# A change to a kernel

A Trainium2 kernel in raw Bass for eight cores. Each change is traced through the code before it is run; then its result is given, and at the end why.

## The inputs

From the reference program:

~~~python
D_MODEL = 1024
BATCH = 8
SEQ = 2048
DEPTH = 4
DEC_BATCH = 128
DEC_SEQ = 1
PAST_LEN = 16384
W_A = D_MODEL
W_B = D_MODEL
W_C = 2 * D_MODEL
POOL_WINDOWS = (2, 4, 8, 16)
POOL_GROUPS = 4
POOL_GW = W_A // POOL_GROUPS
POOL_CTX = 15
SGU_GROUPS = 4
SGU_GW = W_B // SGU_GROUPS
CHUNK = 128
CONV_WIDTH = 3
CONV_CTX = CONV_WIDTH - 1
N_MEM = 256
XA_HEADS = 4
XA_HD = D_MODEL // XA_HEADS
EPS = 1e-6
def setup_inputs(seed: int = 0) -> dict:
    key = jax.random.key(seed)
    ks = jax.random.split(key, 26)
    n_even = (DEPTH + 1) // 2
    n_odd = DEPTH // 2
    def nrm(k, shape, scale=1.0):
        return jax.random.normal(k, shape, jnp.float32) * scale
    return {
        "x_prompt": nrm(ks[0], (BATCH, SEQ, D_MODEL)),
        "x_sample": nrm(ks[1], (DEC_BATCH, DEC_SEQ, D_MODEL)),
        "mem_prompt": nrm(ks[2], (BATCH, N_MEM, D_MODEL)),
        "state_pool": nrm(ks[3], (n_even, DEC_BATCH, POOL_CTX, W_A)),
        "state_conv": nrm(ks[4], (n_odd, DEC_BATCH, CONV_CTX, W_C)),
        "cache_mem_k": nrm(ks[5], (DEPTH, DEC_BATCH, N_MEM, XA_HEADS, XA_HD)),
        "cache_mem_v": nrm(ks[6], (DEPTH, DEC_BATCH, N_MEM, XA_HEADS, XA_HD)),
        "norm_mix_g": 1.0 + nrm(ks[7], (DEPTH, D_MODEL), 0.05),
        "norm_xattn_g": 1.0 + nrm(ks[8], (DEPTH, D_MODEL), 0.05),
        "norm_mem_g": 1.0 + nrm(ks[9], (DEPTH, D_MODEL), 0.05),
        "w_in_ab": nrm(ks[10], (n_even, D_MODEL, 2 * W_A + 3 * W_B), D_MODEL ** -0.5),
        "pool_maps": nrm(ks[11], (n_even, POOL_GROUPS, POOL_GW, POOL_GW), POOL_GW ** -0.5),
        "pool_scale": 0.5 + nrm(ks[12], (n_even, W_A), 0.05),
        "sgu_w": nrm(ks[13], (n_even, SGU_GROUPS, CHUNK, CHUNK), CHUNK ** -0.5),
        "sgu_b": 1.0 + nrm(ks[14], (n_even, SGU_GROUPS, CHUNK), 0.1),
        "sgu_g": 1.0 + nrm(ks[15], (n_even, W_B), 0.05),
        "w_out_ab": nrm(ks[16], (n_even, W_A + W_B, D_MODEL), (W_A + W_B) ** -0.5),
        "w_in_c": nrm(ks[17], (n_odd, D_MODEL, 4 * W_C), D_MODEL ** -0.5),
        "conv_w": nrm(ks[18], (n_odd, CONV_WIDTH, W_C), CONV_WIDTH ** -0.5),
        "w_out_c": nrm(ks[19], (n_odd, W_C, D_MODEL), W_C ** -0.5),
        "w_q": nrm(ks[20], (DEPTH, D_MODEL, D_MODEL), D_MODEL ** -0.5),
        "w_k": nrm(ks[21], (DEPTH, D_MODEL, D_MODEL), D_MODEL ** -0.5),
        "w_v": nrm(ks[22], (DEPTH, D_MODEL, D_MODEL), D_MODEL ** -0.5),
        "w_o": nrm(ks[23], (DEPTH, D_MODEL, D_MODEL), D_MODEL ** -0.5),
        "norm_final_g": 1.0 + nrm(ks[24], (D_MODEL,), 0.05),
    }
~~~

## The kernel

This version passes the check below. Parts that the changes do not touch are left out, as marked.

~~~python
from contextlib import ExitStack
import numpy as np
import concourse.bass as bass
import concourse.mybir as mybir
from concourse.bass_utils import run_bass_kernel_spmd
F32 = mybir.dt.float32
BF16 = mybir.dt.bfloat16
I32 = mybir.dt.int32
AF = mybir.ActivationFunctionType
ALU = mybir.AluOpType
AX = mybir.AxisListType
NCORES = 8
D = 1024
SEQ = 2048
NS = 16
NT = SEQ + NS
DEPTH = 4
EPS = 1e-6
BLK = [(0, 512), (512, 512), (1024, 512), (1536, 512), (2048, NS)]
MBLK = [(0, 416), (416, 416), (832, 416), (1248, 416), (1664, 400)]
POOL_W = (2, 4, 8, 16)
NW = 6
NKV = 6
class Tally:
    def __init__(self, sem, step=1):
        self.sem, self.step = sem, step
        self.count, self.now, self.known = 0, {}, None
    def inc(self, *key):
        self.count += self.step
        self.now[key] = self.count
        return self.sem, self.step
    def at(self, *key):
        return self.sem, (1 if self.known is None else self.known[key])
    def settle(self):
        self.known, self.now, self.count = self.now, {}, 0
class Dry:
    def __getattr__(self, name):
        return self.call
    def call(self, *args, **kw):
        return self
def weight_order():
    cols = lambda name, i, r0, c0: (name, i, r0, 8, c0, 256)
    for i in range(DEPTH):
        j = i // 2
        if i % 2 == 0:
            kv = lambda q: (cols("w_k", i, 0, q * 256), cols("w_v", i, 0, q * 256))
            for g in (3, 2, 1, 0):
# ... lines 48 to 50 left out
                yield cols("w_in_ab", j, 0, D + g * 256)
            yield from kv(0)
            yield "pool_maps", 4 * j, 0, 2, 0, 256
            yield from kv(1)
            for q in range(4):
                yield cols("w_out_ab", j, 0, q * 256)
            for q in range(4):
                yield cols("w_in_ab", j, 0, 3 * D + q * 256)
            yield from kv(2)
            yield from kv(3)
            for q in range(4):
                yield cols("w_in_ab", j, 0, 4 * D + q * 256)
                yield cols("w_in_ab", j, 0, 2 * D + q * 256)
            for q in range(4):
# ... lines 65 to 78 left out
W_ORDER = list(weight_order())
def build_program():
    nc = bass.Bass("TRN2", target_bir_lowering=False)
    def din(name, shape):
        return nc.dram_tensor(name, list(shape), F32, kind="ExternalInput").ap()
    def dout(name, shape):
        return nc.dram_tensor(name, list(shape), F32, kind="ExternalOutput").ap()
# ... lines 86 to 98 left out
    with ExitStack() as st:
        def sb(name, shape, dt):
            return st.enter_context(nc.sbuf_tensor(name, list(shape), dt))
        def tally(name, step=1):
            t = Tally(st.enter_context(nc.semaphore(name)), step)
            tallies.append(t)
            return t
        tallies = []
        MM = tally("mm_done")
        AC = tally("act_done")
        DV = tally("dve_done")
        PO = tally("pool_done")
        WL = [tally("w_slot%d" % s, 16) for s in range(NW)]
        KL = [tally("kv_slot%d" % s, 16) for s in range(NKV)]
        XL = [tally("x_load%d" % s, 16) for s in range(5)]
        GL = tally("gains_load", 16)
        ML = tally("mem_load", 16)
        MC = [tally("mem_chunk%d" % s, 16) for s in range(4)]
        TL = tally("sgu_w_load", 16)
        CL = tally("sgu_w00_load", 16)
        SL = tally("sgu_g_load", 16)
        BL = tally("sgu_b_load", 16)
        PL = tally("state_load", 16)
        CP = tally("state_copied", 16)
        STO = tally("store_small", 16)
        STK = [tally("store_kv%d" % s, 16) for s in range(4)]
        STY = [tally("store_y%d" % s, 16) for s in range(2)]
        XP = sb("XP", [128, 8, NT], F32)
        H = sb("H", [128, 8, NT], BF16)
        YA = sb("YA", [128, 8, NT], BF16)
        WB = sb("WB", [128, NW, 2048], BF16)
        TT = sb("TT", [128, 3, 2080], F32)
        TB = sb("TB", [128, 2, NT], BF16)
        KT = sb("KT", [128, 8, 256], BF16)
        VM = sb("VM", [128, 2, 1024], BF16)
        GV = sb("GV", [128, 216], F32)
        RS = sb("RS", [128, 512], F32)
        RSS = sb("RSS", [128, NS], F32)
        RSM = sb("RSM", [128, 256], F32)
# ... lines 138 to 140 left out
        INVT = sb("INVT", [128, 4, 16], F32)
        IOT = sb("IOT", [128, 16], I32)
        WT = sb("WT", [128, 2, 4, 128], BF16)
        WSC = sb("WSC", [16, 8], F32)
        DG = sb("DG", [16, 8, 16], BF16)
        XAS = sb("XAS", [128, 8, NS], F32)
        XAL = sb("XAL", [128, 8, 15], F32)
        CSUM = sb("CSUM", [128, 8, NS], F32)
        SM1 = sb("SM1", [128, 16], F32)
        SM2 = sb("SM2", [128, 16], F32)
        SCX = sb("SCX", [128, 16, 2, NS], F32)
        CXL = sb("CXL", [128, 2, 16], F32)
        CXS = sb("CXS", [128, 16, NS], F32)
        ES = sb("ES", [128, 2, 64], BF16)
        MX = sb("MX", [128, 2, 4], F32)
        DEN = sb("DEN", [128, 2, 4], F32)
        MX64 = sb("MX64", [64, 1], F32)
        DEN64 = sb("DEN64", [64, 1], F32)
        VST = sb("VST", [128, 2], F32)
        EPSC = sb("EPSC", [128, 1], F32)
        PSA = st.enter_context(nc.psum_tensor("PSA", [128, 8, 512], F32))
        T0, T1, T2 = TT[:, 0, :], TT[:, 1, :], TT[:, 2, :]
        BUF = [T0, T1, T2]
        GVT = TT[:, 1, 0:1024]
        BS8 = TT[:, 1, 1024:2048].rearrange("p (c t) -> p c t", c=8)
        YAf = YA[:].rearrange("p a b -> p (a b)").bitcast(F32)
        MEMT = YAf[:, 0:2048].rearrange("p (k m) -> p k m", k=8)
        MSQ = YA[:].rearrange("p a b -> p (a b)")[:, 4096:6144].rearrange("p (k m) -> p k m", k=8)
        WST = YAf[:, 3072:4096].rearrange("p (j g t) -> p j g t", j=2, g=4)
        SPT = T2[:, 0:1920].rearrange("p (c s r) -> p c s r", c=8, s=NS)
        NSV = T0[0:16, 1040:2064]
        SCXf = SCX[:].rearrange("p f r s -> p (f r s)")
        SS, E64, P64 = SCXf[:, 0:128], SCXf[0:64, 128:384], SCXf[0:64, 384:512].bitcast(BF16)
        JK = TT[:, 0, :].bitcast(BF16)[:, 2080:3104].rearrange("p (a b) -> p a b", a=2)
        EE = TB[:, 0, 0:2048].rearrange("p (u k m) -> p u k m", u=2, k=4)
        PT = TB[:, 1, 0:2048].rearrange("p (u a t) -> p u a t", u=2, a=2)
        KV = [TT[:, k // 2, :].bitcast(BF16)[:, (k % 2) * 2048:(k % 2) * 2048 + 2048] for k in range(NKV)]
        def pool_order():
            return [6, 7, 4, 5, 2, 3, 0, 1]
        def keys(n):
            return KV[n % NKV].rearrange("p (c m) -> p c m", c=8)
        def values(n):
            return KV[n % NKV].rearrange("p (a c) -> p a c", a=2)
        def mnt(i):
            flat = TB[:, 0, 0:2048] if i % 2 else TT[:, 2, :].bitcast(BF16)[:, 0:2048]
            return flat.rearrange("p (k m) -> p k m", k=8)
        def mslot(i, n):
            row = TB[:, 1, :].bitcast(F32) if i % 2 else T2[:, 1024:2048]
            return row[:, (n % 4) * 256:(n % 4) * 256 + 256]
        def gcol(c):
            return GV[:, c:c + 1]
        def two(x):
            return x.rearrange("p (a b) -> p a b", a=2)
        def e1_cfg(ti):
            t0, m = (ti * 128, 128) if ti < 16 else (2048, NS)
            par = ti % 2
            return t0, m, par, ((4, 5) if par == 0 else (0, 1)), ((6, 7) if par == 0 else (2, 3))
        def unit(u):
            return (u // 4, u % 4) if u < 8 else (2 + u % 2, (u - 8) // 2)
        def beside(u):
            h, b = unit(u + 4)
            return [(2 * h + dcc, b) for dcc in range(2)]
        def values_of(u):
            return {12: range(0, 4), 13: range(4, 6), 14: range(6, 9), 15: range(9, 11), 17: (11,), 18: (12,),
                    20: (13,), 21: (14,), 23: (15,)}.get(u, ())
        GRP = {}
        WUSE = {}
        def tensor_engine(pe):
# ... lines 209 to 211 left out
            def own(b, t, *key):
                if b in held:
                    pe.wait_ge(*held[b][0].at(*held[b][1]))
                held[b] = (t, key)
            def acc(t, *key):
                b = ring["b"] % ring["n"]
                if b == ring["kept"]:
                    b = (b + 1) % ring["n"]
                ring["b"] = (b + 1) % ring["n"]
                own(b, t, *key)
                return b
            def weights(*src):
                n = wn["n"]
                wn["n"] += 1
                assert W_ORDER[n] == src
                a, c = src[3], src[5]
                pe.wait_ge(*WL[n % NW].at(n))
                return n, WB[:, n % NW, 0:a * c].rearrange("p (a b) -> p a b", a=a)
            def wcols(wd, r0, nk, c0, ncol):
                return weights(*wd, r0, nk, c0, ncol)
            def proj(w, col0, nk, src, t, name, blks=range(5), fresh=None, table=BLK, order=None,
                     gate=None):
                n, wv = w
# ... lines 235 to 249 left out
            def sums(nn, bi, b=None):
                t0, m = BLK[bi]
                if b is None:
                    b = acc(AC, "ln", nn, bi)
                else:
                    own(b, AC, "ln", nn, bi)
                GRP["ss", nn, bi] = b
                pe.wait_ge(*AC.at("sq", nn, bi))
                for kc in range(8):
                    ins = pe.matmul(PSA[:, b, 0:m], lhsT=onesb[:], rhs=H[:, kc, t0:t0 + m],
                                    start=(kc == 0), stop=(kc == 7))
                ins.then_inc(*MM.inc("ss", nn, bi))
            def out_proj(wd, r0, name, order, early):
                for pr in range(4):
                    w = wcols(wd, r0, 8, pr * 256, 256)
                    for jj in range(2):
                        first = pr == 0 and jj == 0
                        if first:
                            pe.wait_ge(*DV.at(*early))
                        proj(w, jj * 128, 8, YA, DV, ("x", *name, pr * 2 + jj), table=MBLK,
                             order=order if first else None, gate=DV.at("y", *name) if first else None)
            def out_group(name, nn, bi, fc, w, bs, early=None):
                wn, wv = w
                if early:
# ... lines 274 to 291 left out
            def out_blocks(wd, r0, name, nn, early):
                w = []
                bs = None
                for bi in range(4):
                    if bi == 3:
                        bs = acc(DV, "xs", *name)
                        GRP["xs", *name] = bs
                        ring["kept"] = bs
                    for fc in range(8):
                        if bi == 0 and fc % 2 == 0:
                            w.append(wcols(wd, r0, 8, fc * 128, 256))
                        out_group(name, nn, bi, fc, w[fc // 2], bs, early if bi == 0 and fc == 0 else None)
            def memory_sums():
                b = acc(AC, "mln")
                GRP["mss"] = b
                pe.wait_ge(*AC.at("msq"))
                for kc in range(8):
                    ins = pe.matmul(PSA[:, b, 0:256], lhsT=onesb[:], rhs=MSQ[:, kc, :], start=(kc == 0), stop=(kc == 7))
                ins.then_inc(*MM.inc("mss"))
            def memory_kv(i, q):
                MN = mnt(i)
                if i % 2 == 0 and q >= 2:
                    ring["b"] = 0 if q == 2 else 6
                n, wv = wcols(("w_k", i), 0, 8, q * 256, 256)
                if q == 0:
                    pe.wait_ge(*DV.at("mnt", i, 7))
                for jj in range(2):
                    b = acc(AC, "kv", i, q * 4 + jj)
                    GRP["kv", i, q * 4 + jj] = b
                    for kc in range(8):
                        ins = pe.matmul(PSA[:, b, 0:256], lhsT=wv[:, kc, jj * 128:(jj + 1) * 128], rhs=MN[:, kc, :],
                                        start=(kc == 0), stop=(kc == 7))
                    ins.then_inc(*MM.inc("kv", i, q * 4 + jj))
                WUSE[n] = ("kv", i, q * 4 + 1)
                n, wv = wcols(("w_v", i), 0, 8, q * 256, 256)
                for a in range(2):
                    b = acc(AC, "kv", i, q * 4 + 2 + a)
                    GRP["kv", i, q * 4 + 2 + a] = b
                    for kc in range(8):
                        ins = pe.matmul(PSA[:, b, 0:256], lhsT=MN[:, kc, a * 128:(a + 1) * 128], rhs=wv[:, kc, :],
                                        start=(kc == 0), stop=(kc == 7))
                    ins.then_inc(*MM.inc("kv", i, q * 4 + 2 + a))
                WUSE[n] = ("kv", i, q * 4 + 3)
            def even_layer(i):
                j = i // 2
                wab = ("w_in_ab", j)
                def grouped(g):
                    pm = weights("pool_maps", 4 * j + g, 0, 2, 0, 256)
                    pe.wait_ge(*DV.at("pooled", j, g * 2 + 1))
                    for jj in range(2):
                        proj(pm, jj * 128, 2, TB, DV, ("ya", j, g * 2 + jj), table=MBLK)
# ... lines 343 to 366 left out
                        memory_sums()
                memory_kv(i, 0)
                grouped(0)
                memory_kv(i, 1)
                out_proj(("w_out_ab", j), 0, (i, 0), [2, 3, 4, 5, 6, 7, 0, 1], ("ya", j, 3, 4))
                wvs = [wcols(wab, 0, 8, 3 * D + q * 256, 256) for q in range(4)]
                def v_tile(ti):
                    t0, m, par, vb, mb = e1_cfg(ti)
                    for b in vb:
                        own(b, DV, *(("nsv", j) if ti == 16 else ("vn", j, ti)))
                    for q in range(4):
                        for kc in range(8):
                            ins = pe.matmul(PSA[0:m, vb[q // 2], (q % 2) * 256:(q % 2) * 256 + 256],
                                            lhsT=H[:, kc, t0:t0 + m], rhs=wvs[q][1][:, kc, :],
                                            start=(kc == 0), stop=(kc == 7))
                    ins.then_inc(*MM.inc("v", j, ti))
                    for q in range(4):
                        WUSE[wvs[q][0]] = ("v", j, ti)
                def mix_tile(ti):
                    t0, m, par, vb, mb = e1_cfg(ti)
                    vn = TB[0:m, par, 0:1024]
                    if ti == 0:
                        pe.wait_ge(*PO.at("wt"))
                    if ti == 16:
                        own(mb[0], DV, "mixs", j, 7)
                        pe.wait_ge(*DV.at("dg"))
                        pe.wait_ge(*DV.at("vn", j, ti))
                        for cc in range(8):
                            ins = pe.matmul(PSA[:, mb[0], cc * 16:(cc + 1) * 16], lhsT=vn[:, cc * 128:(cc + 1) * 128],
                                            rhs=DG[:, j * 4 + cc // 2, :], start=True, stop=True)
                    else:
                        for b in mb:
                            own(b, DV, "mix", j, ti)
                        pe.wait_ge(*DV.at("vn", j, ti))
                        for cc in range(8):
                            ins = pe.matmul(PSA[:, mb[cc // 4], (cc % 4) * 128:(cc % 4) * 128 + 128],
                                            lhsT=vn[:, cc * 128:(cc + 1) * 128], rhs=WT[:, j, cc // 2, :],
                                            start=True, stop=True)
                    ins.then_inc(*MM.inc("mix", j, ti))
                v_tile(0)
                memory_kv(i, 2)
                for ti in range(1, 17):
                    v_tile(ti)
                    mix_tile(ti - 1)
                memory_kv(i, 3)
                mix_tile(16)
                for pr in range(4):
                    wg = wcols(wab, 0, 8, 4 * D + pr * 256, 256)
# ... lines 415 to 458 left out
                def queries(dc, bi):
                    proj(wq[dc // 2], (dc % 2) * 128, 8, H, AC, ("q", i, dc), [bi], nn if dc == 0 else None)
# ... lines 461 to 473 left out
                def turn(u):
                    b = acc(AC, "pt", i, u)
                    GRP["t", i, u] = b
                    pe.wait_ge(*DV.at("en", i, u))
                    for k in range(4):
                        for mt in range(2):
                            ins = pe.transpose(out=PSA[:, b, :].bitcast(BF16)[:, mt * 512 + k * 128:mt * 512 + k * 128 + 128],
                                               in_=EE[:, u % 2, k, mt * 128:(mt + 1) * 128], identity=identb[:])
                    ins.then_inc(*MM.inc("t", i, u))
                def mixed(u):
                    h = unit(u)[0]
                    pe.wait_ge(*AC.at("pt", i, u))
                    for dcc in range(2):
                        b = acc(DV, "o", i, u, dcc)
                        GRP["pv", i, u, dcc] = b
                        for mt in range(2):
                            ins = pe.matmul(PSA[:, b, :], lhsT=VM[:, mt, (2 * h + dcc) * 128:(2 * h + dcc + 1) * 128],
                                            rhs=PT[:, u % 2, mt, :], start=(mt == 0), stop=(mt == 1))
                        ins.then_inc(*MM.inc("pv", i, u, dcc))
                def sample_scores(s):
                    n = i * 32 + s
                    pe.wait_ge(*KL[n % NKV].at(n))
                    kt = keys(n)
                    for mt in range(2):
                        for h in range(4):
                            c = mt * 64 + s * 4 + h
                            for dcc in range(2):
                                ins = pe.matmul(PSA[:, 7, c:c + 1], lhsT=kt[:, 2 * h + dcc, mt * 128:(mt + 1) * 128],
                                                rhs=YA[:, 2 * h + dcc, 2048 + s:2049 + s],
                                                start=(dcc == 0), stop=(dcc == 1))
                    ins.then_inc(*MM.inc("kv_use", n))
# ... lines 505 to 591 left out
            def final():
                sums(8, 3)
                sums(8, 4)
            pe.wait_ge(*PO.at("identb"))
            for i in range(DEPTH):
                if i % 2 == 0:
# ... lines 598 to 602 left out
        def scalar_engine(act):
            def rstd(nn, bi):
                rs, n = (RSS[:], NS) if bi == 4 else (RS[:], 512)
                act.wait_ge(*MM.at("ss", nn, bi))
                if 0 < bi < 4:
                    act.wait_ge(*DV.at("h", nn, bi - 1, 7))
                act.activation(out=rs, in_=PSA[:, GRP["ss", nn, bi], 0:n], func=AF.Ln, bias=EPSC[:, 0:1],
                               scale=1.0 / D).then_inc(*AC.inc("ln", nn, bi))
                act.wait_ge(*AC.at("ln", nn, bi))
                act.activation(out=rs, in_=rs, func=AF.Exp, scale=-0.5).then_inc(*AC.inc("rs", nn, bi))
            def square(nn, bi, fc):
                t0, n = BLK[bi]
                act.activation(out=H[:, fc, t0:t0 + n], in_=XP[:, fc, t0:t0 + n],
                               func=AF.Square).then_inc(*AC.inc("sq", nn, bi, fc))
                if fc == 7:
                    AC.now["sq", nn, bi] = AC.count
            def out_group(name, nn, bi, fc):
                act.wait_ge(*DV.at("x", *name, fc, bi))
                square(nn, bi, fc)
                if fc == 1 and bi:
                    rstd(nn, bi - 1)
            def out_last(name, nn):
                act.wait_ge(*DV.at("xs", *name))
                act.activation(out=H[:, :, 2048:2064], in_=XP[:, :, 2048:2064],
                               func=AF.Square).then_inc(*AC.inc("sq", nn, 4))
                rstd(nn, 3)
                rstd(nn, 4)
            def out_blocks(name, nn):
                for bi in range(4):
                    for fc in range(8):
                        out_group(name, nn, bi, fc)
                out_last(name, nn)
            def memory_sums():
                act.wait_ge(*ML.at(0))
                act.activation(out=MSQ, in_=MEMT, func=AF.Square).then_inc(*AC.inc("msq"))
                act.wait_ge(*MM.at("mss"))
                act.activation(out=RSM[:], in_=PSA[:, GRP["mss"], 0:256], func=AF.Ln, bias=EPSC[:, 0:1],
                               scale=1.0 / D).then_inc(*AC.inc("mln"))
                act.wait_ge(*AC.at("mln"))
                act.activation(out=RSM[:], in_=RSM[:], func=AF.Exp, scale=-0.5).then_inc(*AC.inc("mrs"))
            def memory_kv(i, q):
                for k in range(4):
                    n = q * 4 + k
                    b = GRP["kv", i, n]
                    act.wait_ge(*MM.at("kv", i, n))
                    if q:
                        act.wait_ge(*STK[n % 4].at(i, n - 4))
                        act.wait_ge(*DV.at("kvc", i, n - 4))
                    act.activation(out=mslot(i, n), in_=PSA[:, b, 0:256], func=AF.Copy).then_inc(*AC.inc("kv", i, n))
            def even_layer(i):
                j = i // 2
# ... lines 654 to 667 left out
                def gates(cc, bi):
                    t0, n = MBLK[bi]
                    b = GRP[("ga", j, cc), bi]
                    act.wait_ge(*MM.at("ga", j, cc, bi))
                    act.activation(out=YA[:, cc, t0:t0 + n], in_=PSA[:, b, 0:n],
                                   func=AF.Silu).then_inc(*AC.inc("ga", j, cc, bi))
                def first_norm(bi):
                    act.wait_ge(*XL[bi].at(0))
                    for fc in range(8):
                        square(0, bi, fc)
                    rstd(0, bi)
# ... lines 679 to 681 left out
                for k, cc in enumerate(pool_order()):
                    if k:
# ... lines 684 to 686 left out
                        if i == 0 and k == 2:
                            act.wait_ge(*PO.at("wt"))
                        for bi in range(5):
                            gates(cc, bi)
                        if i == 0 and k == 1:
                            memory_sums()
                        if k == 7:
                            memory_kv(i, 0)
                            memory_kv(i, 1)
                        continue
                    for bi in range(5):
                        if i == 0 and bi < 4:
# ... lines 699 to 701 left out
                for ti in range(17):
# ... lines 703 to 710 left out
                                   scale=1.0 / D).then_inc(*AC.inc("vln", j, ti))
                    act.wait_ge(*AC.at("vln", j, ti))
                    act.activation(out=vst, in_=vst, func=AF.Exp, scale=-0.5).then_inc(*AC.inc("vrs", j, ti))
                    if ti in (0, 16):
                        memory_kv(i, 2 if ti == 0 else 3)
                for pr in range(4):
                    for jj in range(2):
                        cc = pr * 2 + jj
# ... lines 719 to 759 left out
            def attention(i):
                nxt = 2 * i + 2
                def queries(dc, bi):
                    t0, n = BLK[bi]
                    b = GRP[("q", i, dc), bi]
                    act.wait_ge(*MM.at("q", i, dc, bi))
                    act.activation(out=YA[:, dc, t0:t0 + n], in_=PSA[:, b, 0:n], func=AF.Copy,
                                   scale=-0.0625).then_inc(*AC.inc("q", i, dc, bi))
                def exps(u):
                    if u >= 2:
                        act.wait_ge(*MM.at("t", i, u - 2))
                    for k in range(4):
                        b = GRP["s", i, u, k // 2]
                        act.wait_ge(*DV.at("mx", i, u, k // 2))
                        act.activation(out=EE[:, u % 2, k, :], in_=PSA[:, b, (k % 2) * 256:(k % 2) * 256 + 256],
                                       func=AF.Exp, scale=-1.0, bias=MX[:, u % 2, k:k + 1],
                                       accum_out=DEN[:, u % 2, k:k + 1]).then_inc(*AC.inc("ex", i, u, k))
                def turned(u):
                    b = GRP["t", i, u]
                    act.wait_ge(*MM.at("t", i, u))
                    if u >= 2:
                        act.wait_ge(*MM.at("pv", i, u - 2, 1))
                    act.activation(out=PT[:, u % 2], in_=two(PSA[:, b, :].bitcast(BF16)),
                                   func=AF.Copy).then_inc(*AC.inc("pt", i, u))
# ... lines 784 to 816 left out
                out_last((i, 2), nxt)
            act.wait_ge(*PO.at("epsc"))
            for i in range(DEPTH):
                if i % 2 == 0:
# ... lines 821 to 824 left out
        def vector_engine(dve):
            def gain_base(nn):
                return 112 if nn == 8 else (nn // 2) * 8 + (nn % 2) * 32
            def normed(nn, bi, kc0, kc1):
                t0, n = BLK[bi]
                rs = RSS[:] if bi == 4 else RS[:]
                if kc0 == 0:
                    dve.wait_ge(*AC.at("rs", nn, bi))
                for kc in range(kc0, kc1):
                    out = XP[:, kc, t0:t0 + n] if nn == 8 else H[:, kc, t0:t0 + n]
                    dve.scalar_tensor_tensor(out=out, in0=XP[:, kc, t0:t0 + n], scalar=gcol(gain_base(nn) + kc),
                                             in1=rs, op0=ALU.mult, op1=ALU.mult).then_inc(*DV.inc("h", nn, bi, kc))
            def out_group(name, nn, bi, fc):
                t0, n = BLK[bi]
                b = GRP[("x", *name, fc), bi]
                dve.wait_ge(*MM.at("x", *name, fc, bi))
                dve.tensor_tensor(out=XP[:, fc, t0:t0 + n], in0=PSA[:, b, 0:n], in1=XP[:, fc, t0:t0 + n],
                                  op=ALU.add).then_inc(*DV.inc("x", *name, fc, bi))
                if 2 <= fc <= 5 and bi:
                    normed(nn, bi - 1, 2 * fc - 4, 2 * fc - 2)
            def out_last(name, nn):
                dve.wait_ge(*MM.at("xs", *name))
                dve.tensor_tensor(out=XP[:, :, 2048:2064],
                                  in0=PSA[:, GRP["xs", *name], 0:128].rearrange("p (c s) -> p c s", c=8),
                                  in1=XP[:, :, 2048:2064], op=ALU.add).then_inc(*DV.inc("xs", *name))
                normed(nn, 3, 0, 8)
                normed(nn, 4, 0, 8)
            def out_blocks(name, nn):
                for bi in range(4):
                    for fc in range(8):
                        out_group(name, nn, bi, fc)
                out_last(name, nn)
            def residual(name):
                for fc in range(8):
                    for bi, (t0, n) in enumerate(MBLK):
                        b = GRP[("x", *name, fc), bi]
                        dve.wait_ge(*MM.at("x", *name, fc, bi))
                        dve.tensor_tensor(out=XP[:, fc, t0:t0 + n], in0=PSA[:, b, 0:n], in1=XP[:, fc, t0:t0 + n],
                                          op=ALU.add).then_inc(*DV.inc("x", *name, fc, bi))
            def setup():
                dve.wait_ge(*PO.at("iota"))
                dve.tensor_copy(out=SM1[:], in_=IOT[:]).then_inc(*DV.inc("iot"))
                dve.wait_ge(*DV.at("iot"))
# ... lines 868 to 878 left out
                dve.wait_ge(*CL.at(0))
                dve.wait_ge(*PO.at("ident"))
                for g in range(8):
                    ins = dve.tensor_scalar(out=DG[:, g, :], in0=ident[0:16, 0:16], scalar1=WSC[:, g:g + 1],
                                            scalar2=None, op0=ALU.mult)
                ins.then_inc(*DV.inc("dg"))
            def memory_norm(i, k0=0, k1=8):
                MN = mnt(i)
                if i == 0:
                    dve.wait_ge(*AC.at("mrs"))
                for kc in range(k0, k1):
                    dve.wait_ge(*MC[kc % 4].at(i, kc))
                    dve.scalar_tensor_tensor(out=MN[:, kc, :], in0=mslot(i, kc), scalar=gcol(64 + i * 8 + kc),
                                             in1=RSM[:], op0=ALU.mult, op1=ALU.mult).then_inc(*DV.inc("mnt", i, kc))
            def memory_kv(i, q):
                for k in range(4):
                    n = q * 4 + k
                    out = KT[:, q * 2 + k, :] if k < 2 else VM[:, k - 2, q * 256:(q + 1) * 256]
                    dve.wait_ge(*AC.at("kv", i, n))
                    dve.tensor_copy(out=out, in_=mslot(i, n)).then_inc(*DV.inc("kvc", i, n))
            def even_layer(i):
                j = i // 2
                def pooled(cc):
# ... lines 902 to 905 left out
                    while sh < w:
                        dve.tensor_tensor(out=BUF[nxt][:, 16:2064], in0=BUF[cur][:, 16:2064],
                                          in1=BUF[cur][:, 16 - sh:2064 - sh],
                                          op=ALU.add).then_inc(*DV.inc("psum", j, cc, sh))
                        dve.wait_ge(*DV.at("psum", j, cc, sh))
                        cur = nxt
                        nxt = 2 if cur == 1 else 1
                        sh *= 2
                    S = BUF[cur]
# ... lines 915 to 923 left out
                    dve.tensor_tensor(out=SM2[:], in0=CSUM[:, cc, :], in1=XAS[:, cc, :],
                                      op=ALU.add).then_inc(*DV.inc("sm", j, cc))
                    dve.wait_ge(*DV.at("sm", j, cc))
                    dve.tensor_tensor(out=TB[:, jj, 0:16], in0=SM1[:], in1=T0[:, 16:32], op=ALU.subtract)
                    dve.scalar_tensor_tensor(out=TB[:, jj, 2048:2064], in0=SM2[:], scalar=1.0 / w,
                                             in1=XAS[:, cc, :], op0=ALU.mult,
                                             op1=ALU.subtract).then_inc(*DV.inc("pooled", j, cc))
                def grouped(g):
                    for jj in range(2):
                        cc = g * 2 + jj
                        for bi, (t0, n) in enumerate(MBLK):
                            b = GRP[("ya", j, cc), bi]
                            dve.wait_ge(*MM.at("ya", j, cc, bi))
                            dve.wait_ge(*AC.at("ga", j, cc, bi))
                            dve.scalar_tensor_tensor(out=YA[:, cc, t0:t0 + n], in0=PSA[:, b, 0:n],
                                                     scalar=gcol(96 + j * 8 + cc), in1=YA[:, cc, t0:t0 + n],
                                                     op0=ALU.mult, op1=ALU.mult).then_inc(*DV.inc("ya", j, cc, bi))
# ... lines 941 to 946 left out
                for cc in range(8):
                    w = POOL_W[cc // 2]
                    dve.tensor_reduce(out=CSUM[:, cc, :], in_=SPT[:, cc, :, 16 - w:15], axis=AX.X,
                                      op=ALU.add).then_inc(*DV.inc("csum", j, cc))
                dve.wait_ge(*DV.at("csum", j, 7))
                dve.memset(T2[:, 0:16], 0.0).then_inc(*DV.inc("t2zero", j))
# ... lines 953 to 961 left out
                    if g == 1:
                        memory_norm(i, 0, 4)
                DV.now["y", i, 0] = DV.count
                memory_kv(i, 1)
                residual((i, 0))
                def v_norm(ti):
                    t0, m, par, vb, mb = e1_cfg(ti)
                    vps, vst = PSA[0:m, vb[0]:vb[0] + 2, :], VST[0:m, par:par + 1]
                    dve.wait_ge(*AC.at("vrs", j, ti))
                    if ti >= 2:
                        dve.wait_ge(*MM.at("mix", j, ti - 2))
                    if ti == 0:
                        dve.wait_ge(*SL.at(j))
                    dve.scalar_tensor_tensor(out=two(TB[0:m, par, 0:1024]), in0=vps, scalar=vst, in1=two(GVT[0:m, :]),
                                             op0=ALU.mult, op1=ALU.mult).then_inc(*DV.inc("vn", j, ti))
                    if ti == 16:
                        dve.scalar_tensor_tensor(out=two(NSV), in0=vps, scalar=vst, in1=two(GVT[0:16, :]),
                                                 op0=ALU.mult, op1=ALU.mult).then_inc(*DV.inc("nsv", j))
                def v_mix(ti):
                    t0, m, par, vb, mb = e1_cfg(ti)
                    dve.wait_ge(*MM.at("mix", j, ti))
                    if ti == 0:
                        dve.wait_ge(*BL.at(j))
                    if ti < 16:
                        dve.tensor_tensor(out=YA[:, :, t0:t0 + 128],
                                          in0=PSA[:, mb[0]:mb[0] + 2, :].rearrange("p a (c t) -> p (a c) t", c=4),
                                          in1=BS8, op=ALU.add).then_inc(*DV.inc("mix", j, ti))
                        return
                    for cc in range(8):
                        ins = dve.tensor_scalar(out=YA[:, cc, 2048:2064], in0=PSA[:, mb[0], cc * 16:(cc + 1) * 16],
                                                scalar1=BS8[:, cc, 0:1], scalar2=None, op0=ALU.add)
                    ins.then_inc(*DV.inc("mixs", j, 7))
                v_norm(0)
                memory_kv(i, 2)
                for ti in range(1, 17):
                    v_norm(ti)
                    v_mix(ti - 1)
                memory_kv(i, 3)
                v_mix(16)
                for pr in range(4):
                    for jj in range(2):
# ... lines 1003 to 1016 left out
            def odd_layer(i):
# ... lines 1018 to 1023 left out
                for fc in range(16):
# ... lines 1025 to 1035 left out
                    dve.scalar_tensor_tensor(out=T2[:, 16:2064], in0=T1[:, 15:2063], scalar=gcol(cw + 16),
                                             in1=T2[:, 16:2064], op0=ALU.mult,
                                             op1=ALU.add).then_inc(*DV.inc("conv1", j, fc))
                    dve.wait_ge(*DV.at("cs0", j, fc))
                    dve.scalar_tensor_tensor(out=T2[:, 2064:2080], in0=SCX[:, fc, 1, :], scalar=gcol(cw + 16),
                                             in1=T2[:, 2064:2080], op0=ALU.mult,
                                             op1=ALU.add).then_inc(*DV.inc("cs1", j, fc))
                    dve.wait_ge(*DV.at("cs1", j, fc))
                    dve.scalar_tensor_tensor(out=T2[:, 16:2080], in0=T1[:, 16:2080], scalar=gcol(cw + 32),
                                             in1=T2[:, 16:2080], op0=ALU.mult,
                                             op1=ALU.add).then_inc(*DV.inc("conv2", j, fc))
                    dve.wait_ge(*DV.at("conv2", j, fc))
                    for bi, (t0, n) in enumerate(MBLK):
# ... lines 1049 to 1070 left out
                def lowest(u):
                    for tp in range(2):
                        b = GRP["s", i, u, tp]
                        dve.wait_ge(*MM.at("s", i, u, tp))
                        dve.tensor_reduce(out=MX[:, u % 2, 2 * tp:2 * tp + 2], in_=two(PSA[:, b, :]), axis=AX.X,
                                          op=ALU.min).then_inc(*DV.inc("mx", i, u, tp))
                def weigh(u):
                    dve.wait_ge(*AC.at("ex", i, u, 3))
                    dve.reciprocal(out=DEN[:, u % 2, :], in_=DEN[:, u % 2, :]).then_inc(*DV.inc("rd", i, u))
                    dve.wait_ge(*DV.at("rd", i, u))
                    for k in range(4):
                        ins = dve.tensor_scalar(out=EE[:, u % 2, k, :], in0=EE[:, u % 2, k, :],
                                                scalar1=DEN[:, u % 2, k:k + 1], scalar2=None, op0=ALU.mult)
                    ins.then_inc(*DV.inc("en", i, u))
                def mixed(u):
                    h, bi = unit(u)
                    t0 = BLK[bi][0]
                    for dcc in range(2):
                        b = GRP["pv", i, u, dcc]
                        dve.wait_ge(*MM.at("pv", i, u, dcc))
                        dve.tensor_copy(out=YA[:, 2 * h + dcc, t0:t0 + 512],
                                        in_=PSA[:, b, :]).then_inc(*DV.inc("o", i, u, dcc))
# ... lines 1093 to 1134 left out
        def gpsimd_engine(pool):
            wn = {"n": 0}
            def weights(count):
                for _ in range(count):
                    n = wn["n"]
                    wn["n"] += 1
                    a, c = W_ORDER[n][3], W_ORDER[n][5]
                    if n >= NW:
                        pool.wait_ge(*MM.at(*WUSE[n - NW]))
                    pool.dma_start(out=WB[:, n % NW, 0:a * c], in_=wst_d[n][:, 0:a * c]).then_inc(*WL[n % NW].inc(n))
            def cache(i, first, last):
                for k in range(first, last):
                    n = i * 32 + k
                    if k < NKV:
                        if k == 0 and i % 2:
                            pool.wait_ge(*DV.at("odd", i // 2, 15))
                        elif k == 0:
                            pool.wait_ge(*DV.at("mixs", i // 2, 7))
                            pool.wait_ge(*STO.at("nsv", i // 2))
                            for m in range(4):
                                pool.wait_ge(*STK[m].at(i, 12 + m))
                    else:
                        pool.wait_ge(*MM.at("kv_use", n - NKV))
                    if k < 16:
                        pool.dma_start(out=keys(n), in_=ckt_d[i, k]).then_inc(*KL[n % NKV].inc(n))
                    else:
                        pool.dma_start(out=values(n), in_=cv_d[i, k - 16]).then_inc(*KL[n % NKV].inc(n))
            pool.memset(onesb[:], 1.0).then_inc(*PO.inc("onesb"))
            pool.memset(EPSC[:], EPS).then_inc(*PO.inc("epsc"))
            weights(4)
            pool.memset(ident[:], 1.0).then_inc(*PO.inc("onesf"))
            pool.wait_ge(*PO.at("onesf"))
            pool.affine_select(out=ident[:], in_=ident[:], pattern=[[-1, 128]], compare_op=ALU.is_equal, fill=0.0,
                               base=0, channel_multiplier=1).then_inc(*PO.inc("ident"))
            pool.iota(IOT[:], pattern=[[1, 16]], base=1, channel_multiplier=0).then_inc(*PO.inc("iota"))
            pool.affine_select(out=identb[:], in_=onesb[:], pattern=[[-1, 128]], compare_op=ALU.is_equal, fill=0.0,
                               base=0, channel_multiplier=1).then_inc(*PO.inc("identb"))
            weights(2)
            pool.wait_ge(*TL.at(0))
            for j in range(2):
                ins = pool.affine_select(out=WT[:, j], in_=WST[:, j], pattern=[[0, 4], [1, 128]], compare_op=ALU.is_ge,
                                         fill=0.0, base=0, channel_multiplier=-1)
            ins.then_inc(*PO.inc("wt"))
            for i in range(DEPTH):
                if i % 2 == 0:
                    weights(32 - 6)
                    cache(i, 0, 6)
                    weights(8 + 4)
                else:
                    weights(48 - 6)
                    weights(2)
                    cache(i, 0, 6)
                    weights(2)
                cache(i, 6, 16)
                weights(2)
                cache(i, 16, 22)
                weights(2)
                cache(i, 22, 32)
                if i + 1 < DEPTH:
                    weights(6)
        def sync_engine(sp):
            def memory_load(i):
                for kc in range(8):
                    if kc >= 4:
                        sp.wait_ge(*DV.at("mnt", i, kc - 4))
                    sp.dma_start(out=mslot(i, kc), in_=memt_d[:, kc, :]).then_inc(*MC[kc % 4].inc(i, kc))
            def memory_store(i, n0=0, n1=16):
                for n in range(n0, n1):
                    q, k = n // 4, n % 4
                    sp.wait_ge(*AC.at("kv", i, n))
                    if k < 2:
                        sp.dma_start(out=nmk_d[i][:, q * 2 + k, :], in_=mslot(i, n)).then_inc(*STK[k].inc(i, n))
                    else:
                        sp.dma_start(out=nmv_d[i, k - 2][:, q * 256:(q + 1) * 256],
                                     in_=mslot(i, n)).then_inc(*STK[k].inc(i, n))
            sp.dma_start(out=GV[:], in_=gains_d).then_inc(*GL.inc(0))
            sp.dma_start(out=WSC[:], in_=sgu00_d.partition_broadcast(16)).then_inc(*CL.inc(0))
            for bi in range(5):
                t0, n = BLK[bi]
                sp.dma_start(out=XP[:, :, t0:t0 + n], in_=xt_d[:, :, t0:t0 + n]).then_inc(*XL[bi].inc(0))
            for i in range(DEPTH):
                j = i // 2
# ... lines 1217 to 1238 left out
                    sp.dma_start(out=nsv_d[j], in_=NSV).then_inc(*STO.inc("nsv", j))
                    memory_store(i, 12, 16)
                else:
                    sp.dma_start(out=SCX[:], in_=sconvt_d[j]).then_inc(*PL.inc(i))
                    sp.wait_ge(*MM.at("pv", i - 1, 15, 1))
                    memory_load(i)
                    sp.dma_start(out=nch_d[j], in_=sconv_d[j][:, 1, :]).then_inc(*CP.inc(i))
# ... lines 1246 to 1273 left out
_CACHE = {}
def kernel(**inputs):
# ... lines 1276 to 1279 left out
    I = {k: np.asarray(v) for k, v in inputs.items()}
# ... lines 1281 to 1310 left out
    R = res.results
# ... lines 1312 to 1325 left out
~~~

## The check

Each version is built for the chip and then run in the instruction-level simulator with its race detector on. The run must end, and the outputs must be finite and agree with the reference within bounds. A version can fail by a data race, a semaphore race, a deadlock, NaN or inf, wrong values, a read of memory that it has not written, or a refusal by the build. The simulator fills memory that was never written with NaN and refuses most reads of bytes that still belong to an earlier tile.

## Change 1, to the kernel above

~~~diff
--- before.py
+++ after.py
@@ -51,12 +51,13 @@
                 yield cols("w_in_ab", j, 0, D + g * 256)
             yield from kv(0)
             yield "pool_maps", 4 * j, 0, 2, 0, 256
-            yield from kv(1)
             for q in range(4):
                 yield cols("w_out_ab", j, 0, q * 256)
+                if q == 1:
+                    yield from kv(1)
+            yield from kv(2)
             for q in range(4):
                 yield cols("w_in_ab", j, 0, 3 * D + q * 256)
-            yield from kv(2)
             yield from kv(3)
             for q in range(4):
                 yield cols("w_in_ab", j, 0, 4 * D + q * 256)
@@ -170,6 +171,7 @@
         SPT = T2[:, 0:1920].rearrange("p (c s r) -> p c s r", c=8, s=NS)
         NSV = T0[0:16, 1040:2064]
         SCXf = SCX[:].rearrange("p f r s -> p (f r s)")
+        SQA = SCXf[:, 0:512]
         SS, E64, P64 = SCXf[:, 0:128], SCXf[0:64, 128:384], SCXf[0:64, 384:512].bitcast(BF16)
         JK = TT[:, 0, :].bitcast(BF16)[:, 2080:3104].rearrange("p (a b) -> p a b", a=2)
         EE = TB[:, 0, 0:2048].rearrange("p (u k m) -> p u k m", u=2, k=4)
@@ -254,13 +256,21 @@
                 else:
                     own(b, AC, "ln", nn, bi)
                 GRP["ss", nn, bi] = b
-                pe.wait_ge(*AC.at("sq", nn, bi))
-                for kc in range(8):
+                if nn:
+                    pe.wait_ge(*AC.at("sq", nn, bi))
+                added = nn and bi < 4
+                if added:
+                    pe.wait_ge(*PO.at("added", nn, bi))
+                for kc in (0, 1, 6, 7) if added else range(8):
+                    if nn == 0:
+                        pe.wait_ge(*AC.at("sq", nn, bi, kc))
                     ins = pe.matmul(PSA[:, b, 0:m], lhsT=onesb[:], rhs=H[:, kc, t0:t0 + m],
                                     start=(kc == 0), stop=(kc == 7))
                 ins.then_inc(*MM.inc("ss", nn, bi))
             def out_proj(wd, r0, name, order, early):
                 for pr in range(4):
+                    if pr == 2 and name[0] % 2 == 0:
+                        memory_kv(name[0], 1)
                     w = wcols(wd, r0, 8, pr * 256, 256)
                     for jj in range(2):
                         first = pr == 0 and jj == 0
@@ -308,11 +318,11 @@
                 for kc in range(8):
                     ins = pe.matmul(PSA[:, b, 0:256], lhsT=onesb[:], rhs=MSQ[:, kc, :], start=(kc == 0), stop=(kc == 7))
                 ins.then_inc(*MM.inc("mss"))
-            def memory_kv(i, q):
+            def memory_kv(i, q, w=None):
                 MN = mnt(i)
                 if i % 2 == 0 and q >= 2:
                     ring["b"] = 0 if q == 2 else 6
-                n, wv = wcols(("w_k", i), 0, 8, q * 256, 256)
+                n, wv = w[0] if w else wcols(("w_k", i), 0, 8, q * 256, 256)
                 if q == 0:
                     pe.wait_ge(*DV.at("mnt", i, 7))
                 for jj in range(2):
@@ -323,7 +333,7 @@
                                         start=(kc == 0), stop=(kc == 7))
                     ins.then_inc(*MM.inc("kv", i, q * 4 + jj))
                 WUSE[n] = ("kv", i, q * 4 + 1)
-                n, wv = wcols(("w_v", i), 0, 8, q * 256, 256)
+                n, wv = w[1] if w else wcols(("w_v", i), 0, 8, q * 256, 256)
                 for a in range(2):
                     b = acc(AC, "kv", i, q * 4 + 2 + a)
                     GRP["kv", i, q * 4 + 2 + a] = b
@@ -367,8 +377,8 @@
                         memory_sums()
                 memory_kv(i, 0)
                 grouped(0)
-                memory_kv(i, 1)
                 out_proj(("w_out_ab", j), 0, (i, 0), [2, 3, 4, 5, 6, 7, 0, 1], ("ya", j, 3, 4))
+                wkv = [wcols((name, i), 0, 8, 512, 256) for name in ("w_k", "w_v")]
                 wvs = [wcols(wab, 0, 8, 3 * D + q * 256, 256) for q in range(4)]
                 def v_tile(ti):
                     t0, m, par, vb, mb = e1_cfg(ti)
@@ -404,7 +414,7 @@
                                             start=True, stop=True)
                     ins.then_inc(*MM.inc("mix", j, ti))
                 v_tile(0)
-                memory_kv(i, 2)
+                memory_kv(i, 2, wkv)
                 for ti in range(1, 17):
                     v_tile(ti)
                     mix_tile(ti - 1)
@@ -856,6 +866,8 @@
                 out_last(name, nn)
             def residual(name):
                 for fc in range(8):
+                    if fc == 4 and name[0] % 2 == 0:
+                        memory_kv(name[0], 1)
                     for bi, (t0, n) in enumerate(MBLK):
                         b = GRP[("x", *name, fc), bi]
                         dve.wait_ge(*MM.at("x", *name, fc, bi))
@@ -962,7 +974,6 @@
                     if g == 1:
                         memory_norm(i, 0, 4)
                 DV.now["y", i, 0] = DV.count
-                memory_kv(i, 1)
                 residual((i, 0))
                 def v_norm(ti):
                     t0, m, par, vb, mb = e1_cfg(ti)
@@ -1159,9 +1170,25 @@
                         pool.dma_start(out=keys(n), in_=ckt_d[i, k]).then_inc(*KL[n % NKV].inc(n))
                     else:
                         pool.dma_start(out=values(n), in_=cv_d[i, k - 16]).then_inc(*KL[n % NKV].inc(n))
+            def add(nn, bi, part=(0, 1)):
+                t0, n = BLK[bi]
+                hi, lo = H[:, 0, t0:t0 + n], H[:, 1, t0:t0 + n]
+                for fc in ((1, 2, 3), (4, 5))[part[0]] if len(part) == 1 else (1, 2, 3, 4, 5):
+                    pool.wait_ge(*AC.at("sq", nn, bi, fc))
+                    if fc > 1:
+                        pool.wait_ge(*PO.at("add", nn, bi, fc - 1))
+                    elif bi:
+                        pool.wait_ge(*PO.at("added", nn, bi - 1))
+                    pool.tensor_tensor(out=SQA, in0=hi if fc == 1 else SQA, in1=H[:, fc, t0:t0 + n],
+                                       op=ALU.add).then_inc(*PO.inc("add", nn, bi, fc))
+                if 1 in part:
+                    pool.wait_ge(*PO.at("add", nn, bi, 5))
+                    pool.tensor_copy(out=hi, in_=SQA).then_inc(*PO.inc("high", nn, bi))
+                    pool.wait_ge(*PO.at("high", nn, bi))
+                    pool.tensor_tensor(out=lo, in0=SQA, in1=hi, op=ALU.subtract).then_inc(*PO.inc("added", nn, bi))
             pool.memset(onesb[:], 1.0).then_inc(*PO.inc("onesb"))
             pool.memset(EPSC[:], EPS).then_inc(*PO.inc("epsc"))
-            weights(4)
+            weights(1)
             pool.memset(ident[:], 1.0).then_inc(*PO.inc("onesf"))
             pool.wait_ge(*PO.at("onesf"))
             pool.affine_select(out=ident[:], in_=ident[:], pattern=[[-1, 128]], compare_op=ALU.is_equal, fill=0.0,
@@ -1169,29 +1196,51 @@
             pool.iota(IOT[:], pattern=[[1, 16]], base=1, channel_multiplier=0).then_inc(*PO.inc("iota"))
             pool.affine_select(out=identb[:], in_=onesb[:], pattern=[[-1, 128]], compare_op=ALU.is_equal, fill=0.0,
                                base=0, channel_multiplier=1).then_inc(*PO.inc("identb"))
-            weights(2)
+            pool.wait_ge(*XL[0].at(0))
+            weights(1)
+            pool.wait_ge(*XL[2].at(0))
+            weights(1)
+            pool.wait_ge(*XL[4].at(0))
+            weights(3)
             pool.wait_ge(*TL.at(0))
             for j in range(2):
                 ins = pool.affine_select(out=WT[:, j], in_=WST[:, j], pattern=[[0, 4], [1, 128]], compare_op=ALU.is_ge,
                                          fill=0.0, base=0, channel_multiplier=-1)
             ins.then_inc(*PO.inc("wt"))
             for i in range(DEPTH):
+                nn, nxt = 2 * i + 1, 2 * i + 2
                 if i % 2 == 0:
                     weights(32 - 6)
                     cache(i, 0, 6)
-                    weights(8 + 4)
+                    weights(10)
                 else:
-                    weights(48 - 6)
-                    weights(2)
+                    weights(48 - 4)
                     cache(i, 0, 6)
-                    weights(2)
+                for bi in range(3):
+                    add(nn, bi)
+                weights(1)
+                add(nn, 3)
+                weights(1)
                 cache(i, 6, 16)
                 weights(2)
                 cache(i, 16, 22)
                 weights(2)
-                cache(i, 22, 32)
                 if i + 1 < DEPTH:
-                    weights(6)
+                    weights(2)
+                add(nxt, 0, (0,))
+                cache(i, 22, 26)
+                add(nxt, 0, (1,))
+                cache(i, 26, 28)
+                add(nxt, 1, (0,))
+                cache(i, 28, 31)
+                add(nxt, 1, (1,))
+                cache(i, 31, 32)
+                add(nxt, 2)
+                if i + 1 < DEPTH:
+                    weights(1)
+                add(nxt, 3)
+                if i + 1 < DEPTH:
+                    weights(3)
         def sync_engine(sp):
             def memory_load(i):
                 for kc in range(8):
@@ -1239,6 +1288,7 @@
                     sp.dma_start(out=nsv_d[j], in_=NSV).then_inc(*STO.inc("nsv", j))
                     memory_store(i, 12, 16)
                 else:
+                    sp.wait_ge(*PO.at("added", 2 * i, 3))
                     sp.dma_start(out=SCX[:], in_=sconvt_d[j]).then_inc(*PL.inc(i))
                     sp.wait_ge(*MM.at("pv", i - 1, 15, 1))
                     memory_load(i)
~~~

### Trace

1. The hunks, in order.
 - `weight_order`: kv(1) moves between `w_out_ab` q=1 and q=2; kv(2) moves before the four 3·D columns.
 - `SQA = SCXf[:, 0:512]`: a new name over all of SCX, which SS, E64 and P64 also overlay.
 - `sums`: per-kc waits for nn=0; for nn>0 and bi<4 only kc 0, 1, 6, 7, after `PO.at("added", ...)`.
 - `out_proj`, `memory_kv`, `even_layer`, `residual`: kv(1) runs at pr==2 / fc==4; kv(2) takes preloaded weights `wkv`.
 - GpSimd: `add`, writing SQA, H[:,0] and H[:,1]; XL waits at the start; weight and cache loads rearranged.
 - Sync: the SCX load waits for `("added", 2*i, 3)`.

2. Weight order in an even layer. Through the last `pool_maps` there are 14 loads (8 w_in, kv(0), 4 maps). Then w_out 14, 15; kv(1) 16, 17; w_out 18, 19; kv(2) 20, 21; the v columns 22-25; kv(3) 26, 27; pairs 28-35; second w_out 36-39; w_q 40-43; w_o 44-47. The PE takes pr 0, 1, then `memory_kv(name[0], 1)`, pr 2, 3, then `wkv` with (r0 0, c0 512), then `wvs`. `assert W_ORDER[n] == src` holds, given that the second even output projection is not `out_proj`; that call is left out.

3. Do six held slots stall? `wkv` and `wvs` hold 20-25, exactly NW=6. Load 25 waits for WUSE[19], the last w_out use, earlier on the PE. Loads 26, 27 wait for kv(2), which runs after `v_tile(0)` and needs only 20, 21. No cycle.

4. Pool counts. Start: 1+1+1+3 = 6. Even: 6+26+10+1+1+2+2 = 48. Odd: 6+44+1+1+2+2 = 56, equal to the old 6+42+2+2+2+2. The next layer gets 2+1+3 = 6. The counts agree with the old totals.

5. kv(1) in mid projection: can ACT and DVE block each other? ACT runs kv(0), kv(1) after the gates of k=7, so the gates needed by YA are done. DVE handles fc 0-3, then `memory_kv(..., 1)`. The PE issues pr 0, 1 (fc 0-3), then kv(1). ACT at n=4 needs `STK` and `kvc` of n=0, both from kv(0). Banks taken by kv(1) wait in `own` for residual adds of fc 0-3, which DVE does first. Banks of fc 4 wait for residual adds of fc 3 or for ACT "kv", and neither needs later DVE work. `DV.now["y", i, 0]` still precedes the residual. Closed.

6. Arithmetic of `add`. fc=1: SQA = H0+H1; fc=2..5 add H2..H5, each after `PO.at("add", nn, bi, fc - 1)`. Then hi = bf16(SQA), lo = SQA - hi, so hi+lo+H6+H7 is the sum of eight squares to about 16 bits. The matmuls start at kc 0 and stop at kc 7. All operands are [128, 512] in SBUF, and GpSimd's PSUM access is barred by the Trainium skill's GPSIMD page.

7. H ordering. Are pool writes of H[:,0], H[:,1] ordered with their readers? `("add", ..., 5)` is complete before `hi` is written, so fc=1 has read both rows; `lo` waits for "high". The PE waits for "added" and for "sq" through fc 7. DVE's `normed` rewrites H only after "rs", after MM "ss", after "added". Block 4 keeps all eight kc. For nn=0, `square` supplies every `("sq", 0, bi, kc)` key where `first_norm` is used. Closed.

8. SQA reuse between blocks: bi>0 waits for `("added", nn, bi - 1)`. For bi=0 no such wait is written. Its `AC.at("sq", nn, 0, 1)` follows a residual add of a later projection, and the PE reached that only through the preceding norm's sums, which waited on "added" of block 3. Ordered transitively.

9. SQA against SS, E64, P64. First side: `add(nn, 3)` precedes SS writes, because sample scores use queries, which use block-4 H. The PE calls sums of block 3 and 4 in left-out lines, but the xattn queries over block 3 need that norm. Second side: `add(nxt, 0)` writes SQA after the output-projection matmul of fc=1, block 0. P64 must be transposed to ES before sample values at u=12. The exact PE order of that transpose against the first output group lies in left-out lines. If the transpose is earlier on the PE, in-order matmul completion, as the TensorE page states, closes it.

10. SCX in odd layers. The DMA waits for `("added", 2*i, 3)`, with 2i = nxt of layer i-1, the last use of SQA before it. Reads of SCX by "cs0"/"cs1" precede the odd output projection on DVE, and ACT's squares wait for `DV "x"`, so `add(2i+1, 0)` comes after. Could the Sync wait starve `memory_load(i)`? Its consumer is `memory_norm`, whose odd call is left out; if it sits in `odd_layer`, DVE has already passed all of `out_last`, whose `normed` of block 3 comes after "added".

11. Deadlock through the pool queue, first half. Even: `weights(10)` reaches 42 (41 needs WUSE[35]), so w_out 36-39 are loaded before `add(nn, 0)`. Adds 0-2 need blocks 0-2, whose sums wait only for "added" of the earlier block. Load 42 needs the block-3 use of 36, load 43 that of 37; queries come later. Odd: 50 loads first, the same number as before its cache prefetch.

12. Second half: `add(nxt, 0, (0,))` stands before `cache(i, 22, 26)`, values 6-9. Value 6 is used at u=14 per `values_of`. So fc 0-3 of block 0 must be projected before u=14's values. `unit` completes block 0 at units 8, 9; the keys 12..23 fit four output groups per unit at u=12..15 for blocks 0 and 1 and one per step at 16..23 for block 2, though that loop is left out. Then fc 3 comes at u=12, fc 5 at u=13, before value 10 at u=15 (k=26). Block 1 fc 3 comes at u=14, before value 12 (k=28) at u=18; fc 5 at u=15, before value 15 (k=31) at u=23. Backwards: caches 22-25 need values 0-3 (u=12), 26-27 need 4, 5 (u=13), 28-30 need 6-8 (u=14), 31 needs 9 (u=15). All earlier than the sums that then wait on "added".

13. `weights(2)` before `add(nxt, 0)` needs WUSE[42], WUSE[43]. `beside(u)` ends with unit 15 at u=11, while values 0-5 are already loaded. Next-layer loads 2 and 3-5 follow block 3's use of w_o, whose inputs from the pool, such as "added" of block 2 and `cache(i, 31, 32)`, come earlier in its queue. At the last layer they are skipped. Startup waits on XL depend on unconditional Sync loads; no slot wait exists for n<6.

14. Weighing: no printed line shows a fault. The riskiest accesses are SQA over P64 and the pool queue at u=14; the first is closed on printed lines by `pool.wait_ge(*AC.at("sq", nn, bi, fc))` through PE order, the second by the split of `part`, both with a remainder in left-out loops. The forecast is a pass, with deadlock as the main alternative.

Verdict before the run: it passes the check (chance of passing: 76 in 100).

### Result

The version passed the check. It also gave the right result on a Trainium2 chip.

## Why change 1 passed

A near version deadlocked:

~~~text
DeadlockException: Deadlock detected!
simulate(): machine quiescent with 5 timeline(s) still parked — deadlock:
  Core 0: PE waits for PL, PL waits for PE.
  Core 0: PE is stuck at I-1904 (EventSemaphore, just before kernel.py:328): w_slot0 (Sem104) is 64 and must be >= 80. PL I-30610 (DMACopy, kernel.py:1151) would add 16, but comes 1 instruction after I-30609, where PL is stuck; 30 more instructions would add to it.
  Core 0: PL is stuck at I-30609 (EventSemaphore, just before kernel.py:1151): mm_done (Sem100) is 191 and must be >= 210. PE I-1913 (Matmult, kernel.py:328) would add 1, but comes 9 instructions after I-1904, where PE is stuck; 2038 more instructions would add to it.
[cut]
~~~

From that version to this one (the hunks that bear on the fault; 5 others are left out):

~~~diff
--- before.py
+++ after.py
@@ -54,8 +54,10 @@
             for q in range(4):
                 yield cols("w_out_ab", j, 0, q * 256)
+                if q == 1:
+                    yield from kv(1)
+            yield from kv(2)
             for q in range(4):
                 yield cols("w_in_ab", j, 0, 3 * D + q * 256)
-            for q in range(1, 4):
-                yield from kv(q)
+            yield from kv(3)
             for q in range(4):
                 yield cols("w_in_ab", j, 0, 4 * D + q * 256)
@@ -268,4 +270,6 @@
             def out_proj(wd, r0, name, order, early):
                 for pr in range(4):
+                    if pr == 2 and name[0] % 2 == 0:
+                        memory_kv(name[0], 1)
                     w = wcols(wd, r0, 8, pr * 256, 256)
                     for jj in range(2):
@@ -315,9 +319,9 @@
                     ins = pe.matmul(PSA[:, b, 0:256], lhsT=onesb[:], rhs=MSQ[:, kc, :], start=(kc == 0), stop=(kc == 7))
                 ins.then_inc(*MM.inc("mss"))
-            def memory_kv(i, q):
+            def memory_kv(i, q, w=None):
                 MN = mnt(i)
-                if i % 2 == 0 and q:
-                    ring["b"] = 0 if q == 1 else 6
-                n, wv = wcols(("w_k", i), 0, 8, q * 256, 256)
+                if i % 2 == 0 and q >= 2:
+                    ring["b"] = 0 if q == 2 else 6
+                n, wv = w[0] if w else wcols(("w_k", i), 0, 8, q * 256, 256)
                 if q == 0:
                     pe.wait_ge(*DV.at("mnt", i, 7))
@@ -375,4 +379,5 @@
                 grouped(0)
                 out_proj(("w_out_ab", j), 0, (i, 0), [2, 3, 4, 5, 6, 7, 0, 1], ("ya", j, 3, 4))
+                wkv = [wcols((name, i), 0, 8, 512, 256) for name in ("w_k", "w_v")]
                 wvs = [wcols(wab, 0, 8, 3 * D + q * 256, 256) for q in range(4)]
                 def v_tile(ti):
@@ -410,10 +415,8 @@
                     ins.then_inc(*MM.inc("mix", j, ti))
                 v_tile(0)
-                memory_kv(i, 1)
+                memory_kv(i, 2, wkv)
                 for ti in range(1, 17):
                     v_tile(ti)
                     mix_tile(ti - 1)
-                    if ti == 8:
-                        memory_kv(i, 2)
                 memory_kv(i, 3)
                 mix_tile(16)
~~~

The easiest place to break was the six-slot weight ring while `wvs` stays resident. Each `v_tile` rewrites `WUSE[wvs[q][0]] = ("v", j, ti)`, so these four slots are freed only by tile 16. The code's rule is `pool.wait_ge(*MM.at(*WUSE[n - NW]))`, on one Pool queue in load order.

In the near version the v columns came before kv(1) to kv(3), as loads 18 to 21; kv(1) took 22 and 23, and kv(2) began at 24, in slot 0. The PE wanted it at `if ti == 8:`, while the load waited for the last use of 18, tile 16.

The message fits. `w_slot0` at 64 counts loads 0, 6, 12 and 18; 80 needs load 24. From `mm_done` 191, kv(2) adds 4, then tile 9 adds one v and one mix, and so on through tile 15: 209. The v of tile 16 is 210, exactly what Pool awaits.

Here `yield from kv(2)` precedes the v columns and `wkv = [wcols(...)` takes its weights as 20 and 21; v is 22 to 25. `memory_kv(i, 2, wkv)` runs after tile 0 and frees the two slots for 26 and 27, kv(3), used after tile 16. kv(1), loads 16 and 17, is consumed at `if pr == 2` before any v column.

The trace in hindsight. The forecast was right. Step 3 decided it: it counted `wkv` and `wvs` into 20-25 and found that loads 26 and 27 need only kv(2), which rules out the cycle the near run fell into. Step 14 ranks other risks highest, and its "the first is closed on printed lines" is false: the PE order of the P64 transpose against the first output group is not printed, as step 9 itself says. The counts in steps 4 and 11 recompute. Step 11's "whose sums wait only for "added" of the earlier block" is false as written: `sums` waits for "sq" and for `PO.at("added", nn, bi)` of its own block, and it is the first addition of `add` that waits for the earlier block's "added". Step 2 rests partly on left-out `weight_order` lines; the message's load 24 in slot 0 supports it. Steps 9, 10, 12 and 13 rest on left-out loops, step 12 on a guessed rate of output groups. The pass settles their doubts for the simulator; the reported correct chip run shows no harm there.

To carry over. When loads through a fixed slot ring are reordered and some weights stay held across a loop, find for each load the last use of the load `NW` earlier, and check that the consuming engine reaches that use before it needs the new load.
